# A change to a kernel

A Trainium2 kernel in Tile for eight cores. Each change is traced through the code before it is run; then its result is given, and at the end why.

## The inputs

From the reference program:

~~~python
D_MODEL = 2048
BATCH = 1
SEQ = 512
DEPTH = 1
GMLP_WIDTH = 1024
GMLP_GROUPS = 8
GMLP_GROUP_DIM = GMLP_WIDTH // GMLP_GROUPS
CHUNK = 128
ATTN_HEADS = 8
HEAD_DIM = 128
ATTN_WIDTH = ATTN_HEADS * HEAD_DIM
Q_LORA_RANK = 512
IDX_HEADS = 16
IDX_HEAD_DIM = 64
IDX_ROPE_DIM = 32
INDEX_TOPK = 256
QUERY_BLOCK = 128
ROPE_THETA = 10000.0
FFN_HIDDEN = -(-8 * D_MODEL // (3 * 256)) * 256
N_MOD = 6
NORM_EPS = 1e-6
COL_UV = 0
COL_QLAT = COL_UV + 2 * GMLP_WIDTH
COL_K = COL_QLAT + Q_LORA_RANK
COL_V = COL_K + ATTN_WIDTH
COL_KIDX = COL_V + ATTN_WIDTH
COL_IDXW = COL_KIDX + IDX_HEAD_DIM
COL_GATE = COL_IDXW + IDX_HEADS
IN_COLS = COL_GATE + 2 * D_MODEL
kernel_name = "hybrid_gmlp_dsa_gated_block"
_drawn_inputs = setup_float32
def setup_float32(seed: int = 0) -> dict:
    key = jax.random.key(0)
    ks = iter(jax.random.split(key, 32))
    f32 = jnp.float32
    def nrm(shape, scale):
        return jax.random.normal(next(ks), shape, f32) * scale
    def gain(shape):
        return 1.0 + 0.1 * jax.random.normal(next(ks), shape, f32)
    L = DEPTH
    return {
        "x": nrm((BATCH, SEQ, D_MODEL), 1.0),
        "c": nrm((BATCH, D_MODEL), 1.0),
        "w_mod": nrm((L, D_MODEL, N_MOD * D_MODEL), 0.5 * D_MODEL ** -0.5),
        "b_mod": nrm((L, N_MOD * D_MODEL), 0.01),
        "g_pre_mix": gain((L, D_MODEL)),
        "g_post_mix": gain((L, D_MODEL)),
        "w_in": nrm((L, D_MODEL, IN_COLS), D_MODEL ** -0.5),
        "gmlp_ln_g": gain((L, GMLP_WIDTH)),
        "gmlp_ln_b": nrm((L, GMLP_WIDTH), 0.02),
        "gmlp_w_s": nrm((L, GMLP_GROUPS, CHUNK, CHUNK), CHUNK ** -0.5),
        "gmlp_b_s": gain((L, GMLP_GROUPS, CHUNK)),
        "q_lat_norm_g": gain((L, Q_LORA_RANK)),
        "w_q_up": nrm((L, Q_LORA_RANK, ATTN_WIDTH), Q_LORA_RANK ** -0.5),
        "w_qidx_up": nrm((L, Q_LORA_RANK, IDX_HEADS * IDX_HEAD_DIM), Q_LORA_RANK ** -0.5),
        "kidx_ln_g": gain((L, IDX_HEAD_DIM)),
        "kidx_ln_b": nrm((L, IDX_HEAD_DIM), 0.02),
        "w_proj_a": nrm((L, GMLP_WIDTH, D_MODEL), GMLP_WIDTH ** -0.5),
        "w_proj_b": nrm((L, ATTN_WIDTH, D_MODEL), ATTN_WIDTH ** -0.5),
        "w_out": nrm((L, D_MODEL, D_MODEL), D_MODEL ** -0.5),
        "g_pre_ffn": gain((L, D_MODEL)),
        "g_post_ffn": gain((L, D_MODEL)),
        "w_ffn_gate": nrm((L, D_MODEL, FFN_HIDDEN), D_MODEL ** -0.5),
        "w_ffn_up": nrm((L, D_MODEL, FFN_HIDDEN), D_MODEL ** -0.5),
        "w_ffn_down": nrm((L, FFN_HIDDEN, D_MODEL), FFN_HIDDEN ** -0.5),
    }
def setup_float32(seed=0):
    import zlib
    import numpy as np
    out = dict(_drawn_inputs(seed))
    spreads = {}
    factors = {'b_mod': 3.15,
     'gmlp_ln_b': 21.95,
     'q_lat_norm_g': 2.831,
     'kidx_ln_g': 3.442,
     'kidx_ln_b': 8.0,
     'gmlp_ln_g': 2.705}
    for name, (base, spread) in spreads.items():
        noise = np.random.default_rng([zlib.crc32(name.encode()), seed]).standard_normal(out[name].shape)
        drawn = base * np.exp(spread * noise) if base else spread * noise
        out[name] = __import__('jax').numpy.asarray(drawn.astype(out[name].dtype))
    for name, factor in factors.items():
        out[name] = (out[name] * factor).astype(out[name].dtype)
    return out
def setup_inputs():
    return {k: jnp.asarray(v).astype(jnp.bfloat16) for k, v in setup_float32(0).items()}
~~~

## The kernel

This version passes the check below.

~~~python
import numpy as np
import ml_dtypes
import concourse.bass as bass
import concourse.tile as tile
from concourse import mybir
from concourse.kernels.custom_comms.mesh import tile_mesh_einops_device
BF = mybir.dt.bfloat16
F32 = mybir.dt.float32
I32 = mybir.dt.int32
ALU = mybir.AluOpType
ACTF = mybir.ActivationFunctionType
G8 = [list(range(8))]
E8 = ("core_a", "core_b", "hbm")
NEG = -1e30
EPS = 1e-6
def input_shard_spec():
    return {
        "g_pre_mix": (None, E8),
        "g_post_mix": (None, E8),
        "g_pre_ffn": (None, E8),
        "g_post_ffn": (None, E8),
        "gmlp_ln_g": (None, E8),
        "gmlp_ln_b": (None, E8),
        "gmlp_w_s": (None, E8, None, None),
        "gmlp_b_s": (None, E8, None),
        "w_q_up": (None, None, E8),
        "w_proj_a": (None, None, E8),
        "w_proj_b": (None, None, E8),
        "w_out": (None, E8, None),
        "w_ffn_gate": (None, None, E8),
        "w_ffn_up": (None, None, E8),
        "w_ffn_down": (None, E8, None),
    }
def _consts():
    bf = ml_dtypes.bfloat16
    c = {}
    perm = np.zeros((128, 128), np.float32)
    for d in range(64):
        perm[d + 64, d] = -1.0
        perm[d, d + 64] = 1.0
    s = np.arange(128)
    triu = (s[:, None] <= s[None, :]).astype(np.float32)
    cau = np.where(s[None, :] <= s[:, None], 0.0, NEG)
    grp8 = (s[:, None] // 8 == s[None, :] // 8).astype(np.float32)
    grp64 = (s[:, None] % 64 == s[None, :] % 64).astype(np.float32)
    c["cbf"] = np.concatenate([np.eye(128), grp8, grp64, perm, triu, cau], 1).astype(np.float32).astype(bf)
    inv = 1.0 / (10000.0 ** (np.arange(0, 128, 2, dtype=np.float32) / np.float32(128)))
    ang = np.arange(512, dtype=np.float32)[:, None] * inv[None, :].astype(np.float32)
    cos, sin = np.cos(ang).astype(np.float32), np.sin(ang).astype(np.float32)
    c["cs"] = np.concatenate([cos.T, cos.T, ], 0).astype(np.float32)
    c["cs"] = np.concatenate([c["cs"], np.concatenate([sin.T, sin.T], 0)], 1).astype(bf)
    inv = 1.0 / (10000.0 ** (np.arange(0, 32, 2, dtype=np.float32) / np.float32(32)))
    ang = np.arange(512, dtype=np.float32)[:, None] * inv[None, :].astype(np.float32)
    cos, sin = np.cos(ang).astype(np.float32), np.sin(ang).astype(np.float32)
    rope = np.concatenate([cos, cos, -sin, sin], 1)
    q = np.arange(512)
    cb = np.where(q[None, :] <= q[:, None], 0.0, NEG).astype(np.float32)
    pc = np.zeros((8, 128, 320), np.float32)
    for r in range(8):
        for t in range(4):
            tok = t * 128 + r * 16 + np.arange(16)
            for h in range(2):
                p = h * 64 + t * 16 + np.arange(16)
                pc[r, p, 0:64] = rope[tok]
                pc[r, p, 64:320] = cb[tok][:, h * 256:(h + 1) * 256]
    c["pc"] = pc
    return c
def kernel(tc, ins, outs):
    nc = tc.nc
    pid = nc.sync.partition_id()
    pidg = nc.gpsimd.partition_id()
    pidv = nc.vector.partition_id()
    cst = {k: nc.inline_tensor(v, name="cst_" + k) for k, v in _consts().items()}
    with tc.sbuf_pool(name="sb", bufs=1) as sb, tc.psum_pool(name="psp", bufs=8) as psp:
        with tc.manual_schedule(engines={mybir.EngineType.PE, mybir.EngineType.DVE, mybir.EngineType.Activation, mybir.EngineType.Pool}):
            _body(tc, ins, outs, sb, psp, pid, pidg, pidv, cst)
def _body(tc, ins, outs, sb, psp, pid, pidg, pidv, cst):
    nc = tc.nc
    PE, ACT, DVE, POOL, SP = nc.tensor, nc.scalar, nc.vector, nc.gpsimd, nc.sync
    out = outs[0]
    AX = mybir.AxisListType.X
    def T(shape, dt, name, tag=None, bufs=None):
        kw = {}
        if tag:
            kw["tag"] = tag
        if bufs:
            kw["bufs"] = bufs
        return sb.tile(shape, dt, name=name, **kw)
    cnt = [0]
    def ps(shape=(128, 512), dt=F32):
        cnt[0] += 1
        return psp.tile(list(shape), dt, name=f"ps{cnt[0]}", tag="ps")
    def uq(p):
        cnt[0] += 1
        return f"{p}{cnt[0]}"
    wl = []
    def wdma(o, i, depth=4):
        ins_ = SP.dma_start(out=o, in_=i)
        if len(wl) >= depth:
            tc.add_manual_dep(
                ins_.ins, wl[-depth].ins.name,
                mybir.DependencyInfo(mybir.DependencyClass.Sync, mybir.DependencyReason.DATA),
                reason="pace",
            )
        wl.append(ins_)
    def xchg(o, i, stream, **kw):
        tile_mesh_einops_device(tc, o, i, replica_groups=G8, stream=stream, **kw)
    def mm(o, l, r, a, b):
        PE.matmul(o, l, r, start=a, stop=b)
    wz = T([128, 512], BF, "wz")
    DVE.memset(wz[:], 0.0)
    def warm(n):
        p_ = ps()
        for _ in range(n):
            mm(p_[:], wz[:, 0:128], wz[:], True, True)
    fillers = []
    debt = [0.0]
    bg = []
    bgdebt = [0.0]
    def bgpull(us):
        bgdebt[0] += 0.8 * us
        while bgdebt[0] > 0 and bg:
            try:
                bgdebt[0] -= next(bg[0])
            except StopIteration:
                bg.pop(0)
        if not bg:
            bgdebt[0] = 0.0
    def fill(us):
        us += debt[0]
        while us > 0 and fillers:
            try:
                c = next(fillers[0])
                us -= c
                bgpull(c)
            except StopIteration:
                fillers.pop(0)
        debt[0] = us if fillers else 0.0
    def drain(gen):
        for _ in gen:
            pass
    def fill_until(gen):
        while gen in fillers:
            try:
                bgpull(next(fillers[0]))
            except StopIteration:
                fillers.pop(0)
        debt[0] = 0.0
    def dep(later, earlier):
        tc.add_manual_dep(later.ins, earlier.ins.name,
                          mybir.DependencyInfo(mybir.DependencyClass.Sync, mybir.DependencyReason.DATA), reason="order")
    def act_table(name, after=()):
        p = ACT.preload_act_table_set(name)
        for a in after:
            dep(p, a)
        return p
    act_table("natural_log_exp_and_others")
    epsT = T([128, 1], F32, "epsT")
    DVE.memset(epsT[:], EPS)
    nhalf = T([128, 4], F32, "nhalf")
    DVE.memset(nhalf[:], -0.5)
    ones = T([128, 1], BF, "ones")
    DVE.memset(ones[:], 1.0)
    lb1 = T([2, 128], BF, "lb1")
    DVE.memset(lb1[:], 1.0)
    xts = []
    for t in range(4):
        xt = T([128, 2048], BF, f"xt{t}", "x4", 6)
        wdma(xt[:], ins["x"][0, t * 128:(t + 1) * 128, :])
        xts.append(xt)
        if t == 0:
            cbf = T([128, 768], BF, "cbf")
            SP.dma_start(out=cbf[:], in_=cst["cbf"][:])
    ident, _, _, perm, triu, cau = (cbf[:, i * 128:(i + 1) * 128] for i in range(6))
    prow = T([41, 128], BF, "prow")
    POOL.dma_start(out=prow[24:40, :], in_=ins["c"][0, :].rearrange("(k p) -> k p", p=128))
    for h in range(2):
        POOL.dma_start(
            out=prow[h:12:2, :],
            in_=ins["b_mod"][0, :].rearrange("(q r h p) -> h r q p", q=6, r=8, p=128)[h, bass.ds(pidg, 1)].squeeze(0),
        )
    for i, nm in enumerate(["g_pre_mix", "g_post_mix", "g_pre_ffn", "g_post_ffn"]):
        POOL.dma_start(out=prow[12 + 2 * i:14 + 2 * i, :], in_=ins[nm][0, :].rearrange("(h p) -> h p", p=128))
    POOL.dma_start(out=prow[20:24, :], in_=ins["q_lat_norm_g"][0, :].rearrange("(h p) -> h p", p=128))
    POOL.dma_start(out=prow[40:41, :], in_=ins["gmlp_ln_g"][0:1, :])
    kig = T([64, 64], BF, "kig")
    kib = T([64, 64], BF, "kib")
    POOL.dma_start(out=kig[:], in_=ins["kidx_ln_g"][0:1, :].to_broadcast([64, 64]))
    POOL.dma_start(out=kib[:], in_=ins["kidx_ln_b"][0:1, :].to_broadcast([64, 64]))
    rw1 = T([2, 128], BF, "rw1")
    wmv = ins["w_mod"][0].rearrange("(k p) (q r c) -> p k q r c", p=128, q=6, r=8)
    wm_m = T([128, 16, 2, 256], BF, "wm_m", "big", 4)
    for ch in range(4):
        for q in range(2):
            wdma(wm_m[:, ch * 4:ch * 4 + 4, q, :], wmv[:, ch * 4:ch * 4 + 4, q, bass.ds(pid, 1), :].squeeze(2))
    win = ins["w_in"][0].rearrange("(k p) c -> p k c", p=128)
    def load_cols(dst, base, width, mult, nch, dyn=True):
        step = 16 // nch
        for ch in range(nch):
            sl = slice(ch * step, (ch + 1) * step)
            src = win[:, sl, bass.ds(pid * mult + base, width)] if dyn else win[:, sl, base:base + width]
            wdma(dst[:, sl, :], src)
    wql = T([128, 16, 512], BF, "wql", "big", 4)
    load_cols(wql[:], 2048, 512, 0, 8, dyn=False)
    wki = T([128, 16, 80], BF, "wki", "x4", 6)
    load_cols(wki[:], 4608, 80, 0, 2, dyn=False)
    pc = T([128, 320], F32, "pc")
    wdma(pc[:], cst["pc"][:][bass.ds(pid, 1)].squeeze(0))
    ropei, cb = pc[:, 0:64], pc[:, 64:320]
    cf = T([128, 384], F32, "cf")
    POOL.tensor_copy(out=cf[:], in_=cbf[:, 0:384])
    identf, grp8, grp64 = cf[:, 0:128], cf[:, 128:256], cf[:, 256:384]
    wqi = T([128, 4, 1024], BF, "wqi", "w8a", 1)
    wqiv = ins["w_qidx_up"][0].rearrange("(k p) c -> p k c", p=128)
    wuv = T([128, 16, 4, 128], BF, "wuv", "big", 4)
    def load_uv(ch, a, base):
        ks_ = slice(ch * 4, ch * 4 + 4)
        wdma(wuv[:, ks_, a, :], win[:, ks_, bass.ds(pid * 128 + base, 128)])
    for ch in range(4):
        load_uv(ch, 2, 1024)
        load_uv(ch, 3, 3584)
        if ch < 2:
            for c2 in range(2):
                wdma(wqi[:, 2 * ch + c2:2 * ch + c2 + 1, :], wqiv[:, 2 * ch + c2:2 * ch + c2 + 1, :])
    for ch in range(4):
        load_uv(ch, 1, 2560)
    wq = T([128, 4, 128], BF, "wq")
    wdma(wq[:], ins["w_q_up"][0].rearrange("(k p) c -> p k c", p=128))
    cs = T([128, 1024], BF, "cs")
    wdma(cs[:], cst["cs"][:])
    cosT, sinT = cs[:, 0:512], cs[:, 512:1024]
    for ch in range(4):
        load_uv(ch, 0, 0)
    wg = T([128, 16, 512], BF, "wg", "big", 4)
    load_cols(wg[:, :, 0:256], 4688, 256, 256, 4)
    load_cols(wg[:, :, 256:512], 6736, 256, 256, 4)
    wm_r = [T([128, 16, 2, 256], BF, "wm_r0", "big", 4)]
    def load_mod(w_, qi, q):
        for ch in range(4):
            wdma(w_[:, ch * 4:ch * 4 + 4, qi, :], wmv[:, ch * 4:ch * 4 + 4, q, bass.ds(pid, 1), :].squeeze(2))
    load_mod(wm_r[0], 0, 2)
    load_mod(wm_r[0], 1, 3)
    wm_r.append(T([128, 16, 2, 256], BF, "wm_r1", "big", 4))
    load_mod(wm_r[1], 0, 4)
    load_mod(wm_r[1], 1, 5)
    xown = T([128, 4, 256], BF, "xown")
    wdma(xown[:], ins["x"][0].rearrange("(t r i) (s c) -> r (i s) t c", r=8, i=16, s=8)[bass.ds(pid, 1)].squeeze(0))
    wpab = T([128, 2, 8, 256], BF, "wpab", "w8b", 1)
    wpa, wpb = wpab[:, 0], wpab[:, 1]
    for w_, nm in ((wpa, "w_proj_a"), (wpb, "w_proj_b")):
        for ch in range(2):
            wdma(w_[:, ch * 4:ch * 4 + 4], ins[nm][0].rearrange("(k p) c -> p k c", p=128)[:, ch * 4:ch * 4 + 4])
    wo = T([128, 2, 2048], BF, "wo", "w8a", 1)
    wov = ins["w_out"][0].rearrange("(k p) c -> p k c", p=128)
    for m in range(2):
        for ch in range(2):
            wdma(wo[:, m, ch * 1024:ch * 1024 + 1024], wov[:, m, ch * 1024:ch * 1024 + 1024])
    wsr = T([128, 128], BF, "wsr")
    POOL.dma_start(out=wsr[:], in_=ins["gmlp_w_s"][0, 0])
    POOL.dma_start(out=rw1[1:2, :], in_=ins["gmlp_b_s"][0])
    POOL.dma_start(out=lb1[0:1, :], in_=ins["gmlp_ln_b"][0:1, :])
    def rstd_act(dst, src, mul, P=128):
        l_ = T([P, 1], F32, uq("ln"), "ln", 4)
        ACT.activation(l_[:], src, ACTF.Ln, bias=epsT[0:P], scale=mul)
        return ACT.activation(dst, l_[:], ACTF.Exp, scale=-0.5)
    def rstd_pool(dst, src, n, mul, P=128):
        v_ = T([P, n], F32, uq("rv"), "rv", 4)
        DVE.tensor_scalar(out=v_[:], in0=src, scalar1=mul, scalar2=EPS, op0=ALU.mult, op1=ALU.add)
        POOL.tensor_tensor(out=dst, in0=v_[:], in1=nhalf[0:P, 0:n], op=ALU.pow)
    hT = T([128, 16, 512], BF, "hT", "h16", 1)
    ss = T([128, 4, 2], F32, "ss")
    prm = T([128, 41], F32, "prm")
    cT = T([128, 16], BF, "cT")
    SPL = 1024
    def x_sq(t):
        xt = xts[t]
        jk = T([128, SPL], BF, uq("jk"), "t2k", 5)
        jk2 = T([128, 1024], BF, uq("jk2"), "t2k", 5)
        ACT.activation(jk[:], xt[:, 0:SPL], ACTF.Square, accum_out=ss[:, t, 0:1])
        DVE.tensor_tensor_reduce(out=jk2[:, 0:2048 - SPL], in0=xt[:, SPL:2048], in1=xt[:, SPL:2048], scale=1.0, scalar=0.0, op0=ALU.mult, op1=ALU.add, accum_out=ss[:, t, 1:2])
        s1 = T([128, 1], F32, uq("s1"), "s1", 4)
        DVE.tensor_tensor(out=s1[:], in0=ss[:, t, 0:1], in1=ss[:, t, 1:2], op=ALU.add)
        return s1
    def x_rs(s1):
        rs = T([128, 1], F32, uq("rs"), "rs", 4)
        xr.append(rstd_act(rs[:], s1[:], 1.0 / 2048))
        return rs
    def x_sc(t, rs):
        DVE.tensor_scalar(out=xts[t][:], in0=xts[t][:], scalar1=rs[:], scalar2=None, op0=ALU.mult)
    def x_ev(t):
        for hf in range(2):
            tp = ps((128, 8, 128), BF)
            for j in range(8):
                PE.transpose(tp[:, j, :], xts[t][:, (hf * 8 + j) * 128:(hf * 8 + j + 1) * 128], ident)
            dst = hT[:, hf * 8:hf * 8 + 8, t * 128:(t + 1) * 128]
            if hf == 0:
                ACT.copy(out=dst, in_=tp[:])
            else:
                DVE.tensor_copy(out=dst, in_=tp[:])
    xr = []
    q0 = x_sq(0)
    r0 = x_rs(q0)
    q1 = x_sq(1)
    x_sc(0, r0)
    r1 = x_rs(q1)
    q2 = x_sq(2)
    x_sc(1, r1)
    x_ev(0)
    r2 = x_rs(q2)
    q3 = x_sq(3)
    x_sc(2, r2)
    x_ev(1)
    r3 = x_rs(q3)
    x_sc(3, r3)
    pps = ps((128, 42), BF)
    PE.transpose(pps[:, 0:41], prow[:], ident[0:41, 0:41])
    DVE.tensor_copy(out=prm[:], in_=pps[:, 0:41])
    DVE.tensor_copy(out=cT[:], in_=pps[:, 24:40])
    x_ev(2)
    x_ev(3)
    xr_last = xr[-1]
    def mod_cols(w_, dst):
        for q in range(2):
            for h in range(2):
                for k in range(16):
                    mm(dst[:, q * 2 + h:q * 2 + h + 1], w_[:, k, q, h * 128:(h + 1) * 128], cT[:, k:k + 1], k == 0, k == 15)
    hor = T([128, 16, 64], BF, "hor", "t2k", 5)
    for hf in range(2):
        js = slice(hf * 8, hf * 8 + 8)
        DVE.tensor_copy(
            out=hor[:, js, :].rearrange("p j (t i) -> p j t i", t=4),
            in_=hT[:, js, :].rearrange("p j (t r i) -> p j t r i", r=8, i=16)[:, :, :, bass.ds(pidv, 1), :].squeeze(3),
        )
    mps = ps((128, 4))
    mod_cols(wm_m, mps)
    mraw = T([128, 4], F32, "mraw")
    msrc = T([128, 4], F32, "msrc")
    DVE.tensor_tensor(out=mraw[:], in0=mps[:], in1=prm[:, 0:4], op=ALU.add)
    DVE.scalar_tensor_tensor(out=msrc[:, 0:2], in0=mraw[:, 2:4], scalar=1.0, in1=prm[:, 12:14], op0=ALU.add, op1=ALU.mult)
    DVE.tensor_copy(out=msrc[:, 2:4], in_=mraw[:, 0:2])
    mall = T([128, 8, 4], F32, "mall")
    xchg(mall[:], msrc[:], "A", repeat="R p f -> S p R f")
    ho = T([128, 16, 64], BF, "ho", "t2k", 5)
    def ab1(j):
        return mall[:, j // 2, j % 2:j % 2 + 1], mall[:, j // 2, 2 + j % 2:3 + j % 2]
    warm(8)
    for j in range(16):
        a, b = ab1(j)
        if j % 3 == 2:
            ACT.activation(ho[:, j, :], hor[:, j, :], ACTF.Identity, bias=b, scale=a)
        else:
            DVE.tensor_scalar(out=ho[:, j, :], in0=hor[:, j, :], scalar1=a, scalar2=b, op0=ALU.mult, op1=ALU.add)
    for j in (13, 14, 15):
        a, b = ab1(j)
        POOL.tensor_scalar(out=hT[:, j, :], in0=hT[:, j, :], scalar1=a, scalar2=b, op0=ALU.mult, op1=ALU.add)
    for j in range(8, 13):
        a, b = ab1(j)
        ACT.activation(hT[:, j, :], hT[:, j, :], ACTF.Identity, bias=b, scale=a)
    def affine(j):
        a, b = ab1(j)
        DVE.tensor_scalar(out=hT[:, j, :], in0=hT[:, j, :], scalar1=a, scalar2=b, op0=ALU.mult, op1=ALU.add)
    for j in range(3):
        affine(j)
    tg = T([128, 4, 512], BF, "tg")
    ges = []
    def gates_a():
        pss = [ps(), ps()]
        for k in range(16):
            for m in range(2):
                mm(pss[m][:], wg[:, k, m * 128:m * 128 + 128], hT[:, k, :], k == 0, k == 15)
            yield 0.53
        for m in range(2):
            ACT.activation(tg[:, m, :], pss[m][:], ACTF.Tanh, scale=0.5)
        act_table("natural_log_exp_and_others")
    def gates_b(hf):
        sl = slice(hf * 256, hf * 256 + 256)
        p_ = ps((128, 2, 256))
        for m in range(2):
            for k in range(16):
                mm(p_[:, m, :], wg[:, k, 256 + m * 128:384 + m * 128], hT[:, k, sl], k == 0, k == 15)
                if k % 4 == 3:
                    yield 0.53
        e = T([128, 2, 256], F32, uq("ge"), "t2k", 5)
        ACT.activation(e[:], p_[:], ACTF.Exp, scale=-1.0)
        DVE.tensor_scalar(out=e[:], in0=e[:], scalar1=1e30, scalar2=None, op0=ALU.min)
        ACT.activation(e[:], e[:], ACTF.Ln, bias=1.0)
        ACT.activation(tg[:, 2:4, sl], e[:], ACTF.Exp, scale=-1.0)
    vg = T([128, 4, 128], F32, "vg")
    va = T([128, 4, 128], BF, "va")
    vst = T([128, 4, 6], F32, "vst")
    vsG = T([128, 8, 24], F32, "vsG")
    def f_v():
        vps = [ps((128, 256)) for _ in range(4)]
        for k in range(16):
            for t in range(4):
                mm(vps[t][:], hT[:, k, t * 128:(t + 1) * 128], wuv[:, k, 2:4, :].rearrange("p a b -> p (a b)"), k == 0, k == 15)
            yield 0.53
        for t in range(4):
            ACT.activation(vg[:, t, :], vps[t][:, 0:128], ACTF.Gelu_apprx_tanh)
            ACT.copy(out=va[:, t, :], in_=vps[t][:, 128:256])
            DVE.bn_stats(vst[:, t, :], vg[:, t, :])
        xchg(vsG[:], vst[:].rearrange("p a b -> p (a b)"), "A", repeat="R p f -> S p R f")
    uT = T([128, 512], BF, "uT")
    def f_u():
        up = ps()
        for k in range(16):
            mm(up[:], wuv[:, k, 0, :], hT[:, k, :], k == 0, k == 15)
            if k % 2:
                yield 0.53
        ACT.activation(uT[:], up[:], ACTF.Gelu_apprx_tanh)
    wsT = T([128, 128], BF, "wsT")
    Rsv = T([128, 128], F32, "Rsv")
    def f_sp0():
        wsp = ps((128, 128), BF)
        PE.transpose(wsp[:], wsr[:], ident)
        DVE.tensor_tensor(out=wsT[:], in0=wsp[:], in1=triu, op=ALU.mult)
        yield 0.1
    def f_sp1():
        rp = ps((1, 128))
        mm(rp[:], ones[:], wsT[:], True, True)
        ACT.copy(out=rw1[0:1, :], in_=rp[:])
        yield 0.1
    def f_sp2():
        rp2 = ps((128, 128))
        mm(rp2[:], lb1[:], rw1[:], True, True)
        ACT.copy(out=Rsv[:], in_=rp2[:])
        yield 0.1
    kT = T([128, 512], BF, "kT")
    qT = T([128, 512], BF, "qT")
    qlG = T([128, 8, 256], BF, "qlG", "x4", 6)
    rope_s = {}
    def rope_a(src, nm):
        xb = T([128, 512], BF, uq("xb"), "t1k", 9)
        ACT.copy(out=xb[:], in_=src[:])
        t1 = T([128, 512], BF, uq("t1"), "t1k", 9)
        t2 = T([128, 512], BF, uq("t2"), "t1k", 9)
        DVE.tensor_tensor(out=t1[:], in0=xb[:], in1=cosT, op=ALU.mult)
        DVE.tensor_tensor(out=t2[:], in0=xb[:], in1=sinT, op=ALU.mult)
        rope_s[nm] = (t1, t2)
    def rope_b(dst, nm):
        t1, t2 = rope_s[nm]
        rp = ps()
        mm(rp[:], ident, t1[:], True, False)
        mm(rp[:], perm, t2[:], False, True)
        ACT.copy(out=dst[:], in_=rp[:])
    def f_k():
        kp = ps()
        for k in range(16):
            mm(kp[:], wuv[:, k, 1, :], hT[:, k, :], k == 0, k == 15)
            if k % 2:
                yield 0.53
        rope_a(kp, "k")
    def f_q():
        qp2 = ps()
        qlv = qlG[:].rearrange("p r (k t i) -> p k t r i", k=4, i=16)
        for k in range(4):
            mm(qp2[:].rearrange("p (t r i) -> p t r i", r=8, i=16), wq[:, k, :], qlv[:, k], k == 0, k == 3)
        rope_a(qp2, "q")
        yield 1.05
    def f_rk():
        rope_b(kT, "k")
        yield 0.26
    def f_rq():
        rope_b(qT, "q")
        yield 0.26
    m2raw = T([128, 8], F32, "m2raw")
    m2s = T([128, 8], F32, "m2s")
    m2G = T([128, 8, 8], F32, "m2G")
    Wm = T([128, 256], F32, "Wm")
    Wf = T([128, 256], F32, "Wf")
    ab2 = T([128, 2, 2, 8], F32, "ab2")
    def f_mod(g):
        mp = ps((128, 4))
        mod_cols(wm_r[g], mp)
        DVE.tensor_tensor(out=m2raw[:, g * 4:g * 4 + 4], in0=mp[:], in1=prm[:, 4 + 4 * g:8 + 4 * g], op=ALU.add)
        yield 1.3
        if g == 1:
            POOL.tensor_tensor(out=m2s[:, 0:2], in0=m2raw[:, 0:2], in1=prm[:, 14:16], op=ALU.mult)
            DVE.scalar_tensor_tensor(out=m2s[:, 2:4], in0=m2raw[:, 4:6], scalar=1.0, in1=prm[:, 16:18], op0=ALU.add, op1=ALU.mult)
            POOL.tensor_copy(out=m2s[:, 4:6], in_=m2raw[:, 2:4])
            POOL.tensor_tensor(out=m2s[:, 6:8], in0=m2raw[:, 6:8], in1=prm[:, 18:20], op=ALU.mult)
            xchg(m2G[:], m2s[:], "A", repeat="R p f -> S p R f")
            POOL.tensor_copy(out=ab2[:, 0], in_=m2G[:, :, 2:4].rearrange("p s h -> p h s"))
            POOL.tensor_copy(out=ab2[:, 1], in_=m2G[:, :, 4:6].rearrange("p s h -> p h s"))
    def f_W():
        for dst, c0 in ((Wm, 0), (Wf, 6)):
            wp = ps((128, 256))
            for h in range(2):
                lb = T([128, 16, 8], F32, uq("lb"), "lb", 2)
                POOL.tensor_copy(out=lb[:], in_=m2G[:, :, c0 + h].unsqueeze(1).to_broadcast([128, 16, 8]))
                mm(wp[:, h * 128:(h + 1) * 128], lb[:].rearrange("p a b -> p (a b)"), identf, True, True)
            ACT.copy(out=dst[:], in_=wp[:])
        yield 0.8
    yaG = {}
    vmv = T([128, 4, 2], F32, "vmv")
    vrs = T([128, 4], F32, "vrs")
    def f_sva():
        for t in range(4):
            DVE.bn_aggr(vmv[:, t, :], vsG[:, :, t * 6:t * 6 + 6])
        rstd_pool(vrs[:], vmv[:, :, 1], 4, 1.0)
        yield 0.0
    def f_sv():
        vln = T([128, 4, 128], BF, "vln", "t1k", 9)
        for t in range(4):
            DVE.tensor_scalar(out=vln[:, t, :], in0=vg[:, t, :], scalar1=vmv[:, t, 0:1], scalar2=vrs[:, t:t + 1], op0=ALU.subtract, op1=ALU.mult)
        svp = ps()
        for c in range(4):
            mm(svp[:, c * 128:(c + 1) * 128], vln[:, c, :], wsT[:], True, True)
        sv = T([128, 512], F32, "sv", "t2k", 5)
        DVE.scalar_tensor_tensor(
            out=sv[:].rearrange("p (c t) -> p c t", c=4), in0=svp[:].rearrange("p (c t) -> p c t", c=4), scalar=prm[:, 40:41],
            in1=Rsv[:].unsqueeze(1).to_broadcast([128, 4, 128]), op0=ALU.mult, op1=ALU.add)
        ya = T([128, 512], BF, "ya", "t1k", 9)
        POOL.tensor_tensor(out=ya[:], in0=sv[:], in1=uT[:], op=ALU.mult)
        yaG["t"] = T([128, 8, 512], BF, "yaG", "y8", 2)
        xchg(yaG["t"][:], ya[:], "A", repeat="R p f -> S p R f")
        yield 0.4
    pa = T([128, 2, 512], BF, "pa")
    def f_pa(hf):
        sl = slice(hf * 256, hf * 256 + 256)
        p_ = ps((128, 2, 256))
        for m in range(2):
            for k in range(8):
                mm(p_[:, m, :], wpa[:, k, m * 128:(m + 1) * 128], yaG["t"][:, k, sl], k == 0, k == 7)
                if k % 4 == 3:
                    yield 0.53
        DVE.scalar_tensor_tensor(out=pa[:, :, sl], in0=tg[:, 0:2, sl], scalar=1.0, in1=p_[:], op0=ALU.add, op1=ALU.mult)
    def part(gen, n):
        for _ in range(n):
            try:
                c = next(gen)
            except StopIteration:
                return
            yield c
    gen0, g_sv = gates_a(), f_sv()
    gen0b = part(gen0, 100)
    fillers.extend([f_v(), f_sp0(), f_k(), f_sp1(), f_q(), f_sp2(), f_u(), f_rk(), f_sva(), f_rq(), part(gen0, 5), g_sv, gen0b,
                    f_mod(0), f_mod(1), gates_b(0)])
    qps = ps((128, 256))
    for k in range(16):
        for h in range(2):
            mm(qps[h * 64:h * 64 + 64, :], ho[:, k, :], wql[:, k, h * 256:(h + 1) * 256], k == 0, k == 15)
    kps = ps((128, 80))
    for k in range(16):
        for h in range(2):
            mm(kps[h * 64:h * 64 + 64, :], ho[:, k, :], wki[:, k, :], k == 0, k == 15)
    jq = T([128, 256], BF, "jq", "t1k", 9)
    sq = T([128, 1], F32, "sq")
    ACT.activation(jq[:], qps[:], ACTF.Square, accum_out=sq[:])
    sqp = ps((128, 1))
    mm(sqp[:], grp64, sq[:], True, True)
    rq = T([128, 1], F32, "rq")
    affine(3)
    rstd_pool(rq[:], sqp[:], 1, 1.0 / 512)
    bst = T([64, 6], F32, "bst")
    mv = T([64, 2], F32, "mv")
    DVE.bn_stats(bst[:], kps[0:64, 0:64])
    DVE.bn_aggr(mv[:], bst[:])
    rk = T([64, 1], F32, "rk")
    rstd_pool(rk[:], mv[:, 1:2], 1, 1.0, P=64)
    qn = T([128, 256], BF, "qn")
    DVE.tensor_scalar(out=qn[:], in0=qps[:], scalar1=rq[:], scalar2=None, op0=ALU.mult)
    affine(4)
    kn = T([64, 64], F32, "kn")
    DVE.tensor_scalar(out=kn[:], in0=kps[0:64, 0:64], scalar1=mv[:, 0:1], scalar2=rk[:], op0=ALU.subtract, op1=ALU.mult)
    POOL.tensor_tensor(out=kn[:], in0=kn[:], in1=kig[:], op=ALU.mult)
    POOL.tensor_tensor(out=kn[:], in0=kn[:], in1=kib[:], op=ALU.add)
    kro = T([64, 2, 64], BF, "kro")
    ka = T([64, 32], F32, "ka")
    kb_ = T([64, 32], F32, "kb_")
    POOL.tensor_tensor(out=kb_[:, 0:16], in0=kn[:, 16:32], in1=ropei[0:64, 32:48], op=ALU.mult)
    POOL.tensor_tensor(out=kb_[:, 16:32], in0=kn[:, 0:16], in1=ropei[0:64, 48:64], op=ALU.mult)
    ACT.copy(out=kro[:, :, 32:64], in_=kn[:, 32:64].unsqueeze(1).to_broadcast([64, 2, 32]))
    fill(0.5)
    qtp = ps((128, 2, 128), BF)
    for j in range(2):
        PE.transpose(qtp[:, j, :], qn[:, j * 128:(j + 1) * 128], ident)
    qlo = T([128, 2, 2, 64], BF, "qlo")
    DVE.tensor_tensor(out=qlo[:], in0=qtp[:].rearrange("p j (h q) -> p h j q", h=2),
                      in1=prm[:, 20:24].rearrange("p (h j) -> p h j", h=2).unsqueeze(3).to_broadcast([128, 2, 2, 64]), op=ALU.mult)
    DVE.tensor_tensor(out=ka[:], in0=kn[:, 0:32], in1=ropei[0:64, 0:32], op=ALU.mult)
    affine(5)
    DVE.tensor_tensor(out=kro[:, :, 0:32], in0=ka[:].unsqueeze(1).to_broadcast([64, 2, 32]), in1=kb_[:].unsqueeze(1).to_broadcast([64, 2, 32]), op=ALU.add)
    affine(6)
    affine(7)
    fill(0.5)
    ktp = ps((128, 64), BF)
    def ktr():
        PE.transpose(ktp[:], kro[:].rearrange("p a b -> p (a b)"), ident[0:64, 0:64])
        kio = T([128, 64], BF, "kio")
        DVE.tensor_copy(out=kio[:], in_=ktp[:])
        xchg(kiG[:], kio[:], "B", repeat="R p f -> S p R f")
    kiG = T([128, 8, 64], BF, "kiG")
    wix = T([128, 16], F32, "wix")
    DVE.tensor_scalar(out=wix[:], in0=kps[:, 64:80], scalar1=1.0 / 32, scalar2=None, op0=ALU.mult)
    dw = T([128, 8, 64], BF, "dw", "t1k", 9)
    qr = T([128, 8, 64], BF, "qr", "t1k", 9)
    qp = ps((128, 8, 64))
    for k in range(4):
        for h in range(2):
            mm(qp[h * 64:h * 64 + 64].rearrange("p a b -> p (a b)"), qlo[:, k // 2, k % 2, :], wqi[:, k, h * 512:(h + 1) * 512], k == 0, k == 3)
    ktr()
    ra = T([128, 8, 32], F32, "ra", "t1k", 9)
    rb = T([128, 8, 32], F32, "rb", "t1k", 9)
    def bc(a, b):
        return ropei[:, a:b].unsqueeze(1).to_broadcast([128, 8, b - a])
    DVE.tensor_tensor(out=ra[:], in0=qp[:, :, 0:32], in1=bc(0, 32), op=ALU.mult)
    DVE.tensor_tensor(out=rb[:, :, 0:16], in0=qp[:, :, 16:32], in1=bc(32, 48), op=ALU.mult)
    DVE.tensor_tensor(out=rb[:, :, 16:32], in0=qp[:, :, 0:16], in1=bc(48, 64), op=ALU.mult)
    DVE.tensor_tensor(out=qr[:, :, 0:32], in0=ra[:], in1=rb[:], op=ALU.add)
    ACT.copy(out=qr[:, :, 32:64], in_=qp[:, :, 32:64])
    xchg(qlG[:], qlo[:].rearrange("p h j t -> p (h j t)"), "C", repeat="R p f -> S p R f")
    for h in range(2):
        sl = slice(h * 64, h * 64 + 64)
        POOL.tensor_tensor(
            out=dw[sl],
            in0=ident[sl, sl].unsqueeze(1).to_broadcast([64, 8, 64]),
            in1=wix[sl, h * 8:h * 8 + 8].unsqueeze(2).to_broadcast([64, 8, 64]),
            op=ALU.mult,
        )
    fill(1.0)
    qip = ps((128, 4, 128), BF)
    for a in range(4):
        PE.transpose(qip[:, a, :], qr[:, 2 * a:2 * a + 2, :].rearrange("p a b -> p (a b)"), ident)
    qiT = T([128, 4, 128], BF, "qiT")
    ACT.copy(out=qiT[:], in_=qip[:])
    kin = T([128, 512], BF, "kin", "t1k", 9)
    DVE.tensor_copy(out=kin[:].rearrange("p (t r i) -> p t r i", r=8, i=16), in_=kiG[:].rearrange("p r (t i) -> p t r i", i=16))
    fill(1.0)
    rls = T([128, 8, 512], BF, "rls", "y8", 2)
    for a in range(4):
        lps = [ps(), ps()]
        for e in range(2):
            es = slice(e * 64, e * 64 + 64)
            mm(lps[e][:], qiT[es, a, :], kin[es, :], True, True)
        ACT.activation(rls[:, 2 * a, :], lps[0][:], ACTF.Relu)
        DVE.tensor_scalar(out=rls[:, 2 * a + 1, :], in0=lps[1][:], scalar1=0.0, scalar2=None, op0=ALU.max)
        fill(0.26)
    fill(0.5)
    sps = ps((128, 256))
    for p in range(8):
        for h in range(2):
            mm(sps[h * 64:h * 64 + 64, :], dw[:, p, :], rls[:, p, h * 256:(h + 1) * 256], p == 0, p == 7)
    so = T([128, 256], F32, "so", "t1k", 9)
    sw = T([128, 256], F32, "sw", "t1k", 9)
    DVE.tensor_tensor(out=so[:], in0=sps[:], in1=cb, op=ALU.add)
    tl = T([128, 128], F32, "tl")
    mG = T([128, 4, 512], BF, "mG", "x4", 6)
    def topk():
        cur = so
        for r in range(16):
            DVE.max(out=tl[:, r * 8:r * 8 + 8], in_=cur[:])
            yield 0.46
            if r < 15:
                DVE.match_replace(out=sw[:], in_to_replace=tl[:, r * 8:r * 8 + 8], in_values=cur[:], imm_value=-3e38)
                cur = sw
                yield 0.46
        tb = T([64, 128], F32, "tb")
        DVE.tensor_copy(out=tb[:], in_=tl[64:128, :])
        cm = T([64, 129], F32, "cm")
        DVE.tensor_tensor(out=cm[:, 0:127], in0=tl[0:64, 0:127], in1=tb[:, 126::-1], op=ALU.min)
        DVE.tensor_copy(out=cm[:, 127:128], in_=tl[0:64, 127:128])
        DVE.tensor_copy(out=cm[:, 128:129], in_=tb[:, 127:128])
        th = T([128, 1], F32, "th")
        th0 = T([64, 1], F32, "th0")
        DVE.reduce_max(th0[:], cm[:], axis=AX)
        DVE.tensor_scalar(out=th[0:64], in0=th0[:], scalar1=-1e29, scalar2=None, op0=ALU.max)
        DVE.tensor_scalar(out=th[64:128], in0=th0[:], scalar1=-1e29, scalar2=None, op0=ALU.max)
        mb = T([128, 256], BF, "mb")
        DVE.tensor_scalar(out=mb[:], in0=so[:], scalar1=th[:], scalar2=NEG, op0=ALU.is_lt, op1=ALU.mult)
        with tc.collective(replica_groups=G8, shared_outs=[mG[:]], sems=1, stream="B") as cc:
            inc = 0
            for h in range(2):
                inc += cc.remote_dma_broadcast_einops(
                    mG[:, :, h * 256:(h + 1) * 256], mb[h * 64:(h + 1) * 64, :], remote_sem=cc.sems[0],
                    repeat="R (t i) f -> S (R i) t f", sizes=dict(t=4, i=16))
            cc.wait_inc(cc.sems[0], inc, acquire=[mG[:]])
        yield 2.0
    g_topk = topk()
    bg.append(g_topk)
    scale = 128.0 ** -0.5
    yb = T([128, 512], BF, "yb")
    ptT = T([128, 4, 512], BF, "ptT", "x4", 6)
    ast = {}
    def att_a(t):
        n = (t + 1) * 128
        ap_ = ps()
        mm(ap_[:, 0:n], qT[:, t * 128:(t + 1) * 128], kT[:, 0:n], True, True)
        am = T([128, 512], F32, uq("am"), "t2k", 5)
        mk = cau if t == 0 else mG[:, t, 0:n]
        mx = T([128, 1], F32, uq("mx"), "mx", 4)
        DVE.tensor_tensor_reduce(out=am[:, 0:n], in0=ap_[:, 0:n], in1=mk, scale=1.0, scalar=-3e38, op0=ALU.add, op1=ALU.max, accum_out=mx[:])
        DVE.tensor_scalar(out=mx[:], in0=mx[:], scalar1=-scale, scalar2=None, op0=ALU.mult)
        pb = T([128, 512], BF, uq("pb"), "t1k", 9)
        sm = T([128, 1], F32, uq("sm"), "sm", 4)
        ACT.activation(pb[:, 0:n], am[:, 0:n], ACTF.Exp, bias=mx[:], scale=scale, accum_out=sm[:])
        DVE.reciprocal(sm[:], sm[:])
        DVE.tensor_scalar(out=pb[:, 0:n], in0=pb[:, 0:n], scalar1=sm[:], scalar2=None, op0=ALU.mult)
        ast[t] = pb
    def att_b(t):
        pb = ast[t]
        tp = ps((128, 4, 128), BF)
        for kt in range(t + 1):
            PE.transpose(tp[:, kt, :], pb[:, kt * 128:(kt + 1) * 128], ident)
        ACT.copy(out=ptT[:, 0:t + 1, t * 128:(t + 1) * 128], in_=tp[:, 0:t + 1, :])
    def att_c(t):
        yp = ps((128, 128))
        for kt in range(t + 1):
            mm(yp[:], va[:, kt, :], ptT[:, kt, t * 128:(t + 1) * 128], kt == 0, kt == t)
        DVE.tensor_copy(out=yb[:, t * 128:(t + 1) * 128], in_=yp[:])
    ybG = T([128, 2, 8, 256], BF, "ybG", "y8", 2)
    def yb_ag(hf):
        xchg(ybG[:, hf], yb[:, hf * 256:hf * 256 + 256], "B", repeat="R p f -> S p R f")
    mgT = T([128, 2, 512], BF, "mgT")
    def proj_b(hf):
        sl = slice(hf * 256, hf * 256 + 256)
        pp_ = ps((128, 2, 256))
        tm = T([128, 2, 256], BF, uq("tm"), "t1k", 9)
        for m in range(2):
            for k in range(8):
                mm(pp_[:, m, :], wpb[:, k, m * 128:(m + 1) * 128], ybG[:, hf, k, :], k == 0, k == 7)
            DVE.scalar_tensor_tensor(out=tm[:, m, :], in0=tg[:, 2 + m, sl], scalar=2.0, in1=pp_[:, m, :], op0=ALU.mult, op1=ALU.mult)
            DVE.tensor_tensor(out=mgT[:, m, sl], in0=tm[:, m, :], in1=pa[:, m, sl], op=ALU.add)
    wf = []
    ks = [(0, 6), (6, 11), (11, 16)]
    def load_ffn():
        wgv = ins["w_ffn_gate"][0].rearrange("(k p) c -> p k c", p=128)
        wuv2 = ins["w_ffn_up"][0].rearrange("(k p) c -> p k c", p=128)
        for a, b in ks:
            w_ = T([128, 6, 1408], BF, f"wf{a}", "big", 4)
            for k in range(a, b):
                wdma(w_[:, k - a, 0:704], wgv[:, k, :])
                wdma(w_[:, k - a, 704:1408], wuv2[:, k, :])
            wf.append(w_)
        wd = T([128, 4, 2048], BF, "wd", "big", 4)
        wdx = T([128, 2, 2048], BF, "wdx", "w8b", 1)
        wdv = ins["w_ffn_down"][0]
        for u in range(4):
            wdma(wd[:, u, :], wdv[u * 128:u * 128 + 128, :])
        wdma(wdx[:, 0, :], wdv[512:640, :])
        wdma(wdx[64:128, 1, :], wdv[640:704, :])
        return [wd[:, 0], wd[:, 1], wd[:, 2], wd[:, 3], wdx[:, 0]], wdx[64:128, 1, :]
    x1 = T([128, 4, 256], F32, "x1")
    def rowstat(src):
        jk = T([128, 256], BF, uq("jg"), "jg", 2)
        sg = T([128, 1], F32, uq("sg"), "sg", 4)
        ACT.activation(jk[:], src, ACTF.Square, accum_out=sg[:])
        return sg
    def rowrstd(sg):
        tp = ps((128, 1))
        mm(tp[:], grp8, sg[:], True, True)
        r = T([128, 1], F32, uq("gr"), "gr", 4)
        rstd_act(r[:], tp[:], 1.0 / 2048)
        return r
    def rs_send(src, rc, stream):
        xchg(rc[:], src, stream, rearrange="R (S i) (s c) -> S (i s) R c", sizes=dict(S=8, i=16, s=8, c=256))
    def rs_sum(rc):
        sp_ = ps((128, 256))
        for r in range(8):
            mm(sp_[:], ident, rc[:, r, :], r == 0, r == 7)
        return sp_
    st = [dict() for _ in range(8)]
    def c_wout(t):
        pm = T([128, 2048], BF, uq("pm"), "x4", 6)
        for n in range(4):
            op_ = ps()
            for m in range(2):
                mm(op_[:], mgT[:, m, t * 128:(t + 1) * 128], wo[:, m, n * 512:(n + 1) * 512], m == 0, m == 1)
            if n % 2 == 0:
                ACT.mul(out=pm[:, n * 512:(n + 1) * 512], in_=op_[:], mul=0.5)
            else:
                DVE.tensor_scalar(out=pm[:, n * 512:(n + 1) * 512], in0=op_[:], scalar1=0.5, scalar2=None, op0=ALU.mult)
        st[t]["rc"] = T([128, 8, 256], BF, uq("rc"), "x4", 6)
        rs_send(pm[:], st[t]["rc"], "C")
    def c_sum(t):
        st[t]["mp"] = rs_sum(st[t]["rc"])
        st[t]["sg"] = rowstat(st[t]["mp"][:])
    def c_n1(t):
        mp = st[t]["mp"]
        r1 = rowrstd(st[t]["sg"])
        tmx = T([128, 256], F32, uq("tmx"), "t1k", 9)
        DVE.scalar_tensor_tensor(out=tmx[:], in0=mp[:], scalar=r1[:], in1=Wm[:], op0=ALU.mult, op1=ALU.mult)
        DVE.tensor_tensor(out=x1[:, t, :], in0=tmx[:], in1=xown[:, t, :], op=ALU.add)
        st[t]["sg"] = rowstat(x1[:, t, :])
    def c_n2(t):
        r2 = rowrstd(st[t]["sg"])
        h2 = T([128, 256], BF, uq("h2"), "h2", 2)
        DVE.tensor_scalar(out=h2[:], in0=x1[:, t, :], scalar1=r2[:], scalar2=None, op0=ALU.mult)
        st[t]["h2"] = h2
    def c_tr(t):
        h2 = st[t]["h2"]
        tp = ps((128, 2, 16, 8), BF)
        for h in range(2):
            PE.transpose(tp[:, h].rearrange("p a b -> p (a b)"), h2[:, h * 128:(h + 1) * 128], ident)
        h2f = T([128, 2, 16, 8], F32, uq("h2f"), "t1k", 9)
        h2s = T([128, 2, 8, 16], BF, uq("h2s"), "h2s", 2)
        DVE.tensor_tensor(out=h2f[:], in0=tp[:], in1=ab2[:, 0].unsqueeze(2).to_broadcast([128, 2, 16, 8]), op=ALU.mult)
        DVE.tensor_tensor(out=h2s[:].rearrange("p h s i -> p h i s"), in0=h2f[:], in1=ab2[:, 1].unsqueeze(2).to_broadcast([128, 2, 16, 8]), op=ALU.add)
        xchg(h2G[:, t], h2s[:].rearrange("p a b c -> p (a b c)"), "D", repeat="R p f -> S p R f")
    def wcol(k, ci):
        for w_, (a, b) in zip(wf, ks):
            if a <= k < b:
                w_ = w_[:, k - a]
                break
        if ci[0] == "M":
            return w_[:, 640 + 704 * ci[1]:704 + 704 * ci[1]]
        kind, m = ci
        return w_[:, (0 if kind == "G" else 704) + m * 128:(0 if kind == "G" else 704) + m * 128 + 128]
    def ffn_gu(hf):
        tsl = slice(hf * 256, hf * 256 + 256)
        h2v = h2G[:].rearrange("p t r (h s i) -> p t r h s i", h=2, s=8)
        sgs = {}
        def col(ci):
            p_ = ps((128, 256))
            for jj in range(16):
                s, h = jj // 2, jj % 2
                rhs = h2v[:, 2 * hf:2 * hf + 2, :, h, s, :].rearrange("p t r i -> p (t r) i")
                if ci == "M":
                    for e in range(2):
                        mm(p_[e * 64:e * 64 + 64].rearrange("p (a i) -> p a i", i=16), wcol(jj, ("M", e)), rhs, jj == 0, jj == 15)
                else:
                    mm(p_[:].rearrange("p (a i) -> p a i", i=16), wcol(jj, ci), rhs, jj == 0, jj == 15)
            return p_
        def silu(g_, P, dst):
            e = T([128, 256], F32, uq("e"), "t1k", 9)
            ACT.activation(e[0:P], g_, ACTF.Exp, scale=-1.0)
            DVE.tensor_scalar(out=e[0:P], in0=e[0:P], scalar1=1e30, scalar2=None, op0=ALU.min)
            ACT.activation(e[0:P], e[0:P], ACTF.Ln, bias=1.0)
            ACT.activation(e[0:P], e[0:P], ACTF.Exp, scale=-1.0)
            DVE.tensor_tensor(out=dst, in0=g_, in1=e[0:P], op=ALU.mult)
        for ci in ["M", ("G", 0), ("G", 1), ("U", 0), ("G", 2), ("U", 1), ("G", 3), ("U", 2), ("G", 4), ("U", 3), ("U", 4)]:
            p_ = col(ci)
            if ci == "M":
                sx = T([128, 256], BF, uq("sx"), "sx", 1)
                silu(p_[0:64, :], 64, sx[64:128, :])
                DVE.tensor_tensor(out=aT[64:128, 5, tsl], in0=p_[64:128, :], in1=sx[64:128, :], op=ALU.mult)
            elif ci[0] == "G":
                sgt = T([128, 256], BF, uq("sgt"), "t1k", 9)
                silu(p_[:], 128, sgt[:])
                sgs[ci[1]] = sgt
            else:
                DVE.tensor_tensor(out=aT[:, ci[1], tsl], in0=p_[:], in1=sgs[ci[1]][:], op=ALU.mult)
            yield 2.1
    def d_down(t):
        pf = T([128, 2048], BF, uq("pf"), "x4", 6)
        tk = slice(t * 128, t * 128 + 128)
        for n in range(4):
            cs_ = slice(n * 512, n * 512 + 512)
            op_ = ps()
            mm(op_[:], aT[64:128, 5, tk], wdt[:, cs_], True, False)
            for u in range(5):
                mm(op_[:], aT[:, u, tk], wds[u][:, cs_], False, u == 4)
            if n % 2 == 0:
                ACT.copy(out=pf[:, cs_], in_=op_[:])
            else:
                DVE.tensor_copy(out=pf[:, cs_], in_=op_[:])
            yield 1.5
        st[4 + t]["rc"] = T([128, 8, 256], BF, uq("rc"), "x4", 6)
        rs_send(pf[:], st[4 + t]["rc"], "C")
    def d_sum(t):
        fp = rs_sum(st[4 + t]["rc"])
        st[4 + t]["fp"] = fp
        st[4 + t]["sg"] = rowstat(fp[:])
    def d_out(t):
        fp = st[4 + t]["fp"]
        r1 = rowrstd(st[4 + t]["sg"])
        tmx = T([128, 256], F32, uq("tmx"), "t1k", 9)
        DVE.scalar_tensor_tensor(out=tmx[:], in0=fp[:], scalar=r1[:], in1=Wf[:], op0=ALU.mult, op1=ALU.mult)
        fo = T([128, 256], BF, uq("fo"), "fo", 2)
        DVE.tensor_tensor(out=fo[:], in0=tmx[:], in1=x1[:, t, :], op=ALU.add)
        og = T([128, 2048], BF, uq("og"), "x4", 6)
        xchg(og[:], fo[:], "D", repeat="R (i s) c -> S (R i) (s c)", sizes=dict(i=16, s=8, c=256))
        SP.dma_start(out=out[0, t * 128:(t + 1) * 128, :], in_=og[:])
    wds, wdt = load_ffn()
    h2G = T([128, 4, 8, 256], BF, "h2G", "h16", 1)
    fill_until(gen0b)
    while bg and fillers:
        fill(0.5)
    bgpull(100)
    fillers.append(f_pa(0))
    att_a(0)
    att_a(1)
    att_a(2)
    fill(1.5)
    att_b(0)
    att_b(1)
    fill(0.8)
    att_c(0)
    att_c(1)
    yb_ag(0)
    att_a(3)
    att_b(2)
    fill(100)
    att_c(2)
    drain(f_W())
    fillers.extend([gates_b(1), f_pa(1)])
    att_b(3)
    fill(0.5)
    att_c(3)
    yb_ag(1)
    fill(0.5)
    proj_b(0)
    fill(0.5)
    c_wout(0)
    c_wout(1)
    fill(3)
    c_sum(0)
    fill(1.0)
    c_n1(0)
    fill(0.5)
    c_sum(1)
    fill(1.0)
    c_n2(0)
    c_n1(1)
    fill(100)
    proj_b(1)
    c_tr(0)
    c_n2(1)
    c_wout(2)
    c_tr(1)
    c_wout(3)
    aT = T([128, 6, 512], BF, "aT", "y8", 2)
    g = ffn_gu(0)
    c_sum(2)
    c_n1(2)
    next(g)
    c_sum(3)
    c_n2(2)
    c_n1(3)
    next(g)
    c_tr(2)
    c_n2(3)
    next(g)
    c_tr(3)
    drain(g)
    drain(d_down(0))
    drain(d_down(1))
    g = ffn_gu(1)
    next(g)
    next(g)
    d_sum(0)
    next(g)
    d_out(0)
    next(g)
    d_sum(1)
    next(g)
    d_out(1)
    drain(g)
    drain(d_down(2))
    g = d_down(3)
    next(g)
    next(g)
    next(g)
    d_sum(2)
    next(g)
    d_out(2)
    drain(g)
    d_sum(3)
    d_out(3)
~~~

## The check

Each version is built for the chip and then run in the instruction-level simulator with its race detector on. The run must end, and the outputs must be finite and agree with the reference within bounds. A version can fail by a data race, a semaphore race, a deadlock, NaN or inf, wrong values, a read of memory that it has not written, or a refusal by the build. The simulator fills memory that was never written with NaN and refuses most reads of bytes that still belong to an earlier tile. Tile gives a tile its slot at its first write; tiles of one tag take their slots in the order in which the code first writes them, while other ready work may be reordered; a deadlock over slots is found when the kernel is built. The race detector takes semaphore waits and drains, with what follows from them, as order. Queue order serves between TensorE's matmuls and transposes, except in the row-tile case below; on another engine it does not order a compute instruction's write after an earlier compute instruction's read, whatever the distance. It also counts as data races, when nothing orders them, two engines on one PSUM bank and 32-partition quadrant, reads included; two matmuls from different row tiles of one tiling mode into one bank and quadrant; and two Pool instructions in which different Q7 cores both read or both write the same 16 partitions, the cores being counted from each operand's start partition. A wait on an engine's compute instruction covers its earlier compute instructions. Most reads of SBUF or PSUM bytes last written under another tensor's name are refused, padding included.

## Change 1, to the kernel above

~~~diff
--- before.py
+++ after.py
@@ -217,11 +217,12 @@
         ks_ = slice(ch * 4, ch * 4 + 4)
         wdma(wuv[:, ks_, a, :], win[:, ks_, bass.ds(pid * 128 + base, 128)])
     for ch in range(4):
+        wdma(wqi[:, ch:ch + 1, :], wqiv[:, ch:ch + 1, :])
+    wg = T([128, 16, 512], BF, "wg", "big", 4)
+    load_cols(wg[:, :, 0:256], 4688, 256, 256, 4)
+    for ch in range(4):
         load_uv(ch, 2, 1024)
         load_uv(ch, 3, 3584)
-        if ch < 2:
-            for c2 in range(2):
-                wdma(wqi[:, 2 * ch + c2:2 * ch + c2 + 1, :], wqiv[:, 2 * ch + c2:2 * ch + c2 + 1, :])
     for ch in range(4):
         load_uv(ch, 1, 2560)
     wq = T([128, 4, 128], BF, "wq")
@@ -231,8 +232,6 @@
     cosT, sinT = cs[:, 0:512], cs[:, 512:1024]
     for ch in range(4):
         load_uv(ch, 0, 0)
-    wg = T([128, 16, 512], BF, "wg", "big", 4)
-    load_cols(wg[:, :, 0:256], 4688, 256, 256, 4)
     load_cols(wg[:, :, 256:512], 6736, 256, 256, 4)
     wm_r = [T([128, 16, 2, 256], BF, "wm_r0", "big", 4)]
     def load_mod(w_, qi, q):
@@ -371,7 +370,6 @@
             yield 0.53
         for m in range(2):
             ACT.activation(tg[:, m, :], pss[m][:], ACTF.Tanh, scale=0.5)
-        act_table("natural_log_exp_and_others")
     def gates_b(hf):
         sl = slice(hf * 256, hf * 256 + 256)
         p_ = ps((128, 2, 256))
@@ -408,6 +406,7 @@
             if k % 2:
                 yield 0.53
         ACT.activation(uT[:], up[:], ACTF.Gelu_apprx_tanh)
+        act_table("natural_log_exp_and_others")
     wsT = T([128, 128], BF, "wsT")
     Rsv = T([128, 128], F32, "Rsv")
     def f_sp0():
@@ -532,10 +531,8 @@
             except StopIteration:
                 return
             yield c
-    gen0, g_sv = gates_a(), f_sv()
-    gen0b = part(gen0, 100)
-    fillers.extend([f_v(), f_sp0(), f_k(), f_sp1(), f_q(), f_sp2(), f_u(), f_rk(), f_sva(), f_rq(), part(gen0, 5), g_sv, gen0b,
-                    f_mod(0), f_mod(1), gates_b(0)])
+    g_sv, g_u = f_sv(), f_u()
+    fillers.extend([gates_a(), f_v(), f_sp0(), f_k(), f_sp1(), f_q(), f_sp2(), g_u, f_rk(), f_sva(), f_rq(), f_mod(0), g_sv, f_mod(1), gates_b(0)])
     qps = ps((128, 256))
     for k in range(16):
         for h in range(2):
@@ -873,7 +870,7 @@
         SP.dma_start(out=out[0, t * 128:(t + 1) * 128, :], in_=og[:])
     wds, wdt = load_ffn()
     h2G = T([128, 4, 8, 256], BF, "h2G", "h16", 1)
-    fill_until(gen0b)
+    fill_until(g_u)
     while bg and fillers:
         fill(0.5)
     bgpull(100)
~~~

### Trace

1. The hunks, in order.
 - Loads: `wqi` becomes four `wdma` calls at once. `wg` (tag "big", 4 slots) and its first half load now precede `wuv`.
 - The old `wg` line and first-half load go; the second half stays after `load_uv(ch, 0, 0)`.
 - `gates_a` loses its `act_table`; `f_u` gains one after its Gelu.
 - `fillers` is rebuilt: `gates_a(), f_v(), f_sp0(), f_k(), f_sp1(), f_q(), f_sp2(), g_u, f_rk(), f_sva(), f_rq(), f_mod(0), g_sv, f_mod(1), gates_b(0)`. `part` is no longer called.
 - `fill_until(gen0b)` becomes `fill_until(g_u)`.

2. `wqi` coverage. The old calls wrote rows 2*ch+c2 for ch 0, 1 and c2 0, 1, which is rows 0 to 3. The new loop writes `wqi[:, ch:ch + 1, :]` for ch 0 to 3, the same four rows with the same sources. The later read `wqi[:, k, h * 512:(h + 1) * 512]`, k 0 to 3, is covered.

3. Slots of tag "big". The first-write order was wm_m, wql, wuv, wg, wm_r0, wm_r1, wf0, wf6, wf11, wd. It is now wm_m, wql, wg, wuv, wm_r0, and so on. Each slot is 16 KiB per partition or slightly more (wf is 6*1408*2 = 16896 bytes), and the size of the tag does not change. wm_r0 needs wm_m, last read in `mod_cols(wm_m, mps)`. wm_r1 needs wql, last read in the qps loop. wf0 now takes whichever of wg and wuv frees first, or waits for wg.
 Question: can a load that waits for wg close a cycle? wg is last read by `gates_b(1)`, which reads hT and wg only; its PE predecessors are the attention instructions, which need no wf tile. Before the change wf6 waited on that same read. The wf tiles are first read in `ffn_gu`, after `gates_b(1)`. No cycle appears; the cost is a later start of the FFN loads.

4. `wg` bytes. Columns 0:256 are written early and 256:512 after `load_uv(ch, 0, 0)`. `gates_a` reads `m * 128:m * 128 + 128` for m 0, 1, columns 0 to 255. `gates_b` reads 256 to 511. Both have writers earlier in the code.

5. Activation tables. Tanh now comes first, then the Gelu of `f_v`, the Gelu of `f_u`, then the load of `natural_log_exp_and_others`. Between them the main line runs Square, Relu and copies on ACT; `rstd_pool` uses DVE and Pool. The first Exp is in `att_a` or `gates_b(0)`, both emitted after `f_u`. The Trainium skill, on ScalarE's activation LUTs, says a back-end pass loads the set before each activation that needs one, so a hint placed elsewhere changes time, not values.

6. PSUM tiles. During the early fills `gates_a` holds two banks in place of the four of `f_v`. With qps, kps and one or two of qtp, ktp, qp, qip or lps, at most about seven are open (qps is finished once qn is read; kps ends at wix). `f_v` opens its four after `gates_a` has read its pair with Tanh and after sps has been read into `so`. Eight banks suffice.

7. The filler order for data. `f_q` reads qlG, sent on stream "C" in the main line before any later fill reaches it. `g_sv` comes after `f_sva` (vmv, vrs), `f_sp2` (Rsv), `f_sp0` (wsT) and `f_u` (uT). `f_mod(1)` reads m2raw 0:4 of `f_mod(0)`. These hold inside the list.

8. The question is what has been emitted when `att_a(0)` is reached. It reads `mm(ap_[:, 0:n], qT[:, t * 128:(t + 1) * 128], kT[:, 0:n], True, True)`. The only writer of kT is `rope_b(kT, "k")` in `f_rk`, and of qT `rope_b(qT, "q")` in `f_rq`. Before the change `gen0b` stood after both in the list, so `fill_until(gen0b)` had emitted them. Now `g_u` stands before both, so `fill_until(g_u)` stops with `f_rk()` at `fillers[0]`. Everything then rests on `while bg and fillers: fill(0.5)`, which runs only while `bg` is not empty.

9. Count of the fills before `bg.append(g_topk)`: 0.5, 0.5, 1.0, 1.0, four of 0.26, 0.5, a total of 4.54. `debt` carries the overshoot, so the pulls are the least n with 0.53n >= 4.54: n = 9, 4.77. All nine are in `gates_a`, leaving 7 of its 16 yields. `bg` is empty during these, so `bgdebt` is reset to 0.

10. Work from there to the end of `g_u`:
 - `gates_a`: 7 × 0.53 = 3.71
 - `f_v`: 16 × 0.53 = 8.48, sum 12.19
 - `f_sp0`: 0.1, sum 12.29
 - `f_k`: yields at odd k, 8 × 0.53 = 4.24, sum 16.53
 - `f_sp1`: 0.1, sum 16.63
 - `f_q`: 1.05, sum 17.68
 - `f_sp2`: 0.1, sum 17.78
 - `f_u`: 8 × 0.53 = 4.24, sum 22.02

11. Work of `topk`: 16 yields for max and 15 for match_replace give 31 × 0.46 = 14.26, and the last yield is 2.0, total 16.26. `bgpull` credits 0.8 of each filler cost. The credit passes 16.26 at 16.26 / 0.8 = 20.33 of filler work. At that point the next `next(bg[0])` raises StopIteration and `bg.pop(0)` empties the list. That lies inside `f_u`, between 17.78 and 22.02; at the end of `f_u` the credit is 17.62. So `bg` is empty before `g_u` leaves `fillers`.

12. Continuation. `g_u` is popped, `fill_until` returns, and `while bg and fillers` is false at once. `bgpull(100)` does nothing. `fillers.append(f_pa(0))` adds at the tail. `att_a(0)`, `att_a(1)` and `att_a(2)` are emitted with no fill between. The first fill after them is `fill(1.5)`, which is where `f_rk` (0.26), `f_sva` and `f_rq` (0.26) are first emitted.

13. Could anything put the writes first on the machine? PE is in `manual_schedule`, so its order is the order of the code, and the write of kT is an `ACT.copy` fed by PE matmuls that stand after the three score matmuls. At the emission of `att_a(0)` the tiles kT and qT have no earlier write to depend on; the later copy would wait on the read instead. No earlier tile of those names exists. The read is of bytes never written under those names.

14. Remaining places, briefly. After `fill(1.5)` the list reaches `f_mod(0)`; `fill(0.8)` reaches `g_sv` and `f_mod(1)`; `fill(100)` empties it, so m2G is ready for `f_W` and pa, tg for `proj_b`. The tag "t1k" holds t1 and t2 of k and q plus pb of three tiles, seven of nine. Neither adds a fault.

15. Weighing. The certain fault is the use of qT and kT by three score matmuls before `f_rk` and `f_rq` are emitted, and it comes from fixed arithmetic in the builder code, on every schedule. It could also show as a refusal when the builder finds a read of a tile with no slot, since a tile gets its slot at its first write; the printed lines do not show that handling. Forecast: the version fails by a read of memory that has not been written.

Verdict before the run: it reads memory that it has not written, or goes out of bounds (chance of passing: 3 in 100).

### Result

The version read memory that it had not written, or went out of bounds.

~~~text
concourse.bass_interp.WorkerFailure: Worker process crashed during simulation: 1 (exit code 1), 2 (exit code 1), 3 (exit code 1), 5 (exit code 1)
Worker 1 raised RuntimeError: Attempt to read data for sbuf tensor qT_497 (id: 74) accessed memory that's uninitialized
(The other workers' errors are in this exception's `raised`, and on stderr.)
~~~

## Trying a fix

Steps 8 to 13 found this fault: the refused tensor qT_497 on worker 1 is the qT that att_a(0) reads before f_rq. The change's fill_until(g_u) set it off. A repair must emit f_rk and f_rq before the scores; waiting for f_rq covers both in the new order.

~~~diff
--- before.py
+++ after.py
@@ -532,6 +532,6 @@
                 return
             yield c
-    g_sv, g_u = f_sv(), f_u()
-    fillers.extend([gates_a(), f_v(), f_sp0(), f_k(), f_sp1(), f_q(), f_sp2(), g_u, f_rk(), f_sva(), f_rq(), f_mod(0), g_sv, f_mod(1), gates_b(0)])
+    g_sv, g_rq = f_sv(), f_rq()
+    fillers.extend([gates_a(), f_v(), f_sp0(), f_k(), f_sp1(), f_q(), f_sp2(), f_u(), f_rk(), f_sva(), g_rq, f_mod(0), g_sv, f_mod(1), gates_b(0)])
     qps = ps((128, 256))
     for k in range(16):
@@ -871,5 +871,5 @@
     wds, wdt = load_ffn()
     h2G = T([128, 4, 8, 256], BF, "h2G", "h16", 1)
-    fill_until(g_u)
+    fill_until(g_rq)
     while bg and fillers:
         fill(0.5)
~~~

The list is taken from its head, so once g_rq is gone f_u, f_rk and f_rq have all been emitted, and kT and qT are written before att_a(0). Tag t1k then holds only the pb tiles, and no new PSUM tile is kept open. The remaining risk is the changed order of the big loads or of g_sv after three att_a calls, which the first fault could hide; fill(1.5) still emits g_sv before yb_ag(0). Chance of passing: 88 in 100.

The patched version passed the check.

The run confirms that ending the wait at `g_rq` puts both rope halves before the scores, and that no second fault showed; the patched version was not run on a chip. It cures the fault and keeps the change's load and filler order. It gives up the chance of emitting `f_rk`, `f_sva` and `f_rq` between the attention steps. The two edits were run only together.

## Why change 1 failed

The deciding rule, refusal of bytes never written, is the check's. `bg` empties after the fifth yield of `f_u`, at 20.43, so the loop `while bg and fillers` cannot save the order.

A chip would be harmed (not run): the Trainium skill on TensorE says matmuls run in program order, and the rope matmuls come after the score matmuls, so the scores would use stale SBUF bytes.

The trace in hindsight. Step 8 found the early stop, and steps 9 to 12 decided it; their 4.54, nine pulls, 22.02, 16.26 and 20.33 all recount correctly. Step 5 is false twice. "Between them the main line runs Square, Relu and copies on ACT": by step 9's own count `gates_a` still has 7 yields left after the last early fill, so Tanh is emitted after the Square of `jq` and every Relu. "The first Exp is in `att_a` or `gates_b(0)`": `rstd_act` already uses Exp for the four x tiles. Neither touches the finding. Step 3's "wf6 waited on that same read" assumes a slot order that the code does not show; the patched version passed with the new order of the "big" tiles. The first result settles the doubt of step 15: the build accepted the kernel and the simulator refused the read.

To carry over. When a list of generators is reordered and the marker of `fill_until` changes, check that each producer of what follows stands at or before the new marker or is emitted by a later fill before its first read, and count whether a loop such as `while bg and fillers` still runs.
